# A change to a kernel

A Trainium2 kernel in raw Bass. Each change is traced through the code before it is run; then its result is given, and at the end why.

## The inputs

From the reference program:

~~~python
D_MODEL = 1024
BATCH = 1
SEQ = 256
DEPTH = 2
MIX_WIDTH = D_MODEL
ATT_WIDTH = MIX_WIDTH // 2
FOURIER_WIDTH = MIX_WIDTH - ATT_WIDTH
N_HEADS = 8
HEAD_DIM = ATT_WIDTH // (2 * N_HEADS)
V_HEAD_DIM = 2 * HEAD_DIM
N_FGROUPS = 4
FGROUP_DIM = FOURIER_WIDTH // N_FGROUPS
IN_COLS = 3 * ATT_WIDTH + FOURIER_WIDTH
D_FF = ((8 * D_MODEL + 3 * 256 - 1) // (3 * 256)) * 256
Q_BLOCK = 128
LN_EPS = 1e-5
SUBLN_EPS = 1e-5
ALPHA = (2.0 * DEPTH) ** 0.25
BETA = (8.0 * DEPTH) ** -0.25
LAMBDA_STD = 0.1
DEPTH_2 = 1
N_ATTN_HEADS = 8
HEAD_DIM_2 = 64
ATTN_WIDTH = N_ATTN_HEADS * HEAD_DIM_2
N_CONV_GROUPS = 8
CONV_GROUP_DIM = 64
CONV_WIDTH = N_CONV_GROUPS * CONV_GROUP_DIM
CONV_KSIZE = 3
D_FF_2 = 2816
N_SUBLAYERS = 3
N_MOD = 3
EPS = 1e-6
FFN_RES_WEIGHT = 0.5
MIX_IN_WIDTH = 3 * CONV_WIDTH + 3 * ATTN_WIDTH + 2 * D_MODEL
_drawn_inputs = setup_inputs
def setup_inputs(seed=0):
    out = dict(first_inputs(seed))
    for name, value in second_inputs(seed + 1).items():
        if name != "x":
            out[name + "_2"] = value
    return out
def setup_inputs(seed=0):
    import zlib
    import numpy as np
    out = dict(_drawn_inputs(seed))
    spreads = {}
    factors = {'ln_in_g': 4.515,
     'ln_in_b': 3.253,
     'lam_params': 4.548,
     'subln_g': 8.0,
     'b_f': 8.0,
     'ln1_g': 3.511,
     'ln1_b': 3.409,
     'ln2_g': 3.604,
     'ln2_b': 3.498,
     'norm1_g_2': 8.0,
     'norm2_g_2': 7.262,
     'b_merge_2': 8.0,
     'norm3_g_2': 64.0,
     'final_g_2': 7.961,
     'w_attn_out_2': 3.144}
    for name, (base, spread) in spreads.items():
        noise = np.random.default_rng([zlib.crc32(name.encode()), seed]).standard_normal(out[name].shape)
        drawn = base * np.exp(spread * noise) if base else spread * noise
        out[name] = __import__('jax').numpy.asarray(drawn.astype(out[name].dtype))
    for name, factor in factors.items():
        out[name] = (out[name] * factor).astype(out[name].dtype)
    return out
~~~

## The kernel

This version passes the check below. Parts that the changes do not touch are left out, as marked.

~~~python
import math
from contextlib import ExitStack
import numpy as np
import concourse.bass as bass
from concourse import mybir
F32 = mybir.dt.float32
F32R = mybir.dt.float32r
ALU = mybir.AluOpType
ACT = mybir.ActivationFunctionType
AX_X = mybir.AxisListType.X
P = 128
S = 256
D = 1024
# ... lines 14 to 18 left out
VD = 64
GROUPS = 4
# ... lines 21 to 31 left out
SHIFT_SCALE = 2 * KT
HALF = 512
# ... lines 34 to 39 left out
LNI_G, LNI_B, C_COL, B_ADA, NORM_G, B_MERGE, CONV_W = 0, 8, 16, 24, 96, 120, 136
# ... lines 41 to 45 left out
COS = S // 2 + 1
HUGE = 3.0e38
V0, V1, Q0, K0, Q1, K1, U0, U1, O0, G0 = 0, 1, 2, 3, 4, 5, 6, 7, 8, 12
def fused_blocks(nc, x, stream, ada, w_f, layer_params, common_params, rows, consts32, out):
    with ExitStack() as ctx:
        def sb(name, shape, dt=F32):
            return ctx.enter_context(nc.sbuf_tensor(name, shape, dt))
        def sem(name):
            return ctx.enter_context(nc.semaphore(name))
# ... lines 55 to 67 left out
        wf = [sb(f"wf{l}", [P, GROUPS, P]) for l in range(DEPTH)]
        tables = sb("tables", [P, 2, GROUPS * P])
# ... lines 70 to 83 left out
        def view(n, **dims):
            at = used[0]
            used[0] += n
            assert used[0] <= WORK
            return work[:, at:at + n]
        gate_act = view(2 * S)
        hidden = view(2 * S)
        ffn_end = used[0]
        used[0] = ffn_end
        qT = view(4 * S).rearrange("p (k n) -> p k n", k=4)
        kT = view(4 * S).rearrange("p (k n) -> p k n", k=4)
# ... lines 95 to 97 left out
        gate_rest = view(2 * S)
        up_sum = view(2 * S)
        used[0] = attn_end
        u_s = view(GROUPS * S).rearrange("p (g n) -> p g n", g=GROUPS)
        heads_at = used[0]
        spectrum = view(2 * GROUPS * P).rearrange("p (f n) -> p f n", f=2)
        y_full = view(2 * S).rearrange("p (b n) -> p b n", b=2)
        used[0] = heads_at
        probs = view(3 * 4 * S).rearrange("p (b c m n) -> p b c m n", b=3, c=2, m=2)
        gate_sums = work[:, used[0]:used[0] + D]
        on_s = view(2 * 2 * S).rearrange("p (f m n) -> p f m n", f=2, m=2)
        lam_prod = view(2 * HD)
        v_at = used[0]
# ... lines 111 to 117 stand in the diff
        ada_raw = work[:, attn_end:attn_end + KT * ADA_COLS].rearrange("p (k n) -> p k n", k=KT)
        used[0] = attn_end
        gate_b = view(4 * S).rearrange("p (k n) -> p k n", k=4)
        gate_c = view(4 * S).rearrange("p (k n) -> p k n", k=4)
        branch = work[:, attn_end:attn_end + KT * S].rearrange("p (k n) -> p k n", k=KT)
        vpad = view(4 * (S + 2)).rearrange("p (k n) -> p k n", k=4)
        conv_y = view(4 * S).rearrange("p (k n) -> p k n", k=4)
# ... lines 125 to 128 left out
        soft = [view(384), view(384), view(384)]
        soft_hi = [buf[:, :, :].rearrange("p k n -> p (k n)")[:, 0:384] for buf in (hid_hi, hid_hi2)]
        soft_lo = [buf[:, :, :].rearrange("p k n -> p (k n)")[:, 0:384] for buf in (hid_lo, hid_lo2)]
        log_a = view(4 * 384).rearrange("p (b n) -> p b n", b=4)
# ... lines 133 to 137 left out
        dft_cos, dft_sin = c32[:, DFT_S:DFT_S + COS], c32[:, DFT_S + COS:DFT_S + S]
# ... lines 139 to 155 left out
        y_bias = small[:, 132:136]
        offset = small[:, 128:129]
        banks = ctx.enter_context(nc.psum_tensor("bank", [P, 8, 512], F32))
        B = [banks[:, i, :] for i in range(8)]
# ... lines 160 to 207 left out
        left_summed = sem("left_summed")
# ... lines 209 to 255 left out
        mix_a_hi = sem("mix_a_hi")
        mix_a_ready = sem("mix_a_ready")
        folded_ready = sem("folded_ready")
        first_done = sem("first_done")
        y_bias_ready = sem("y_bias_ready")
        spectrum_done = sem("spectrum_done")
# ... lines 262 to 267 stand in the diff
        z_done = sem("z_done")
        soft_step = sem("soft_step")
        soft_raw = sem("soft_raw")
        tri_ready = sem("tri_ready")
        soft_hi_ready = sem("soft_hi_ready")
        soft_ready = sem("soft_ready")
# ... lines 274 to 296 left out
        def chunk(tiles, slot, kt):
            return tiles[slot][:, :].rearrange("p (k n) -> p k n", k=kt)
        def back(n):
            return n if n < 2 * DEPTH else n - 1
        def half_of(n, m):
            return 2 * n + m if n not in (4, 5) else 4 + n + 2 * m
# ... lines 303 to 309 stand in the diff
        def landed(t, j):
            return 16 * (t + (j // SLOTS + 1))
        MIX_T = (DEPTH * LAYER_CHUNKS + 3 * FT) // SLOTS
        FFN1_T = DEPTH * LAYER_CHUNKS // SLOTS
        assert LAYER_CHUNKS % SLOTS == 0 and (3 * FT) % SLOTS == 0
        LT = LAYER_CHUNKS // SLOTS
# ... lines 316 to 345 left out
        def _(pool):
# ... lines 347 to 355 left out
            def residual_stream(n, chunks):
# ... lines 357 to 365 left out
                for b in range(4):
                    cols = slice(b % 2 * HALF, (b % 2 + 1) * HALF)
                    pool.wait_ge(h_scaled, 4 * n + b + 1)
                    nc.gpsimd.tensor_tensor(h[:, b // 2, cols], h[:, b // 2, cols], gain_rows[:, 1, cols], ALU.add)\
# ... lines 370 to 415 left out
        def _(pe):
# ... lines 417 to 425 left out
            def projection(t, j, bank, xh, xl, ks=range(KT), order=tuple(range(KT)), natural=False, before=None):
# ... lines 427 to 429 left out
                for i in ks:
# ... lines 431 to 433 left out
                    for n in range(2):
                        cols = slice(n * P, (n + 1) * P)
                        if natural:
                            last = passes(bank[:, n * S:(n + 1) * S], wh[:, k, :], wl[:, k, :], xh[:, k, cols],
                                          xl[:, k, cols], True, i == 0 and n == 0, i == KT - 1)
                        else:
                            last = passes(bank[:, n * S:(n + 1) * S], wh[:, k, cols], wl[:, k, cols], xh[:, k, :],
# ... lines 441 to 541 left out
            def last_to_residual(n, t, j, sources, before=lambda k: None, between=lambda: None, spare=None):
# ... lines 543 to 546 left out
                if spare is None:
# ... lines 548 to 551 left out
                to_residual(t, j, sources[0], True, banks=(3,), part=left, out=spare[:, left])
                to_residual(t, j + 1, sources[1], False, banks=(3,), stop=True, part=left, out=spare[:, left],
                            done=left_done)
                pe.wait_ge(left_added, HALVED.index(n) + 1)
# ... lines 556 to 587 left out
            def last_downs(n, t, j, step):
                def between():
                    pe.wait_ge(hid_ready, step + 2)
                    if n in HALVED:
                        pe.wait_ge(gate_ready, step + 2)
                pe.wait_ge(hid_ready, step + 1)
                last_to_residual(n, t, j, ((hid_hi, hid_lo, (0, 1)), (hid_hi2, hid_lo2, (0, 1))), between=between,
                                 spare=B[0] if n in HALVED else None)
# ... lines 596 to 614 left out
            def left_read(n, c):
                if c == 1:
                    pe.wait_ge(left_summed, HALVED.index(n) + 1)
            def sum_gates(f, pair, free=lambda c: None):
                for c in range(2):
                    free(c)
                    at = SHIFT_SCALE * P + c * HALF
                    nc.tensor.matmul(pair[c][:, :], ones, ada_acc[:, at:at + HALF], start=True, stop=True)\
# ... lines 623 to 645 left out
            for l in range(DEPTH):
# ... lines 647 to 658 left out
                def transpose_a(h):
                    bank = B[3] if h < 4 else B[0]
                    if h >= 1:
                        pe.wait_ge(aT_ready, 8 * l + h)
                    for m in range(2):
                        pe.wait_ge(a_ready, 16 * l + (2 * h + m + 1))
                        for kk in range(2):
                            last = nc.tensor.transpose(bank[:, kk * S + m * P:kk * S + (m + 1) * P],
                                                       probs[:, h % 3, 0, m, kk * P:(kk + 1) * P], ident)
                    last.then_inc(aT_done, 1)
                def values(h):
                    pe.wait_ge(aT_ready, 8 * l + (h + 1))
                    bank = B[2 + h // 4]
                    for m in range(2):
                        at = m * S + h % 4 * VD
                        for kk in range(2):
                            last = nc.tensor.matmul(bank[:, at:at + VD], aT_s[:, h % 2, kk, m * P:(m + 1) * P],
# ... lines 676 to 685 left out
                def first_token(g):
                    last = nc.tensor.matmul(B[2][:, g:g + 1], tables[:, 0, g * P:(g + 1) * P], u_s[:, g, 0:1],
                                            start=True, stop=True, skip_group_check=True)
                    if g == GROUPS - 1:
                        last.then_inc(first_done, 1)
                def fourier_features(f):
                    pe.wait_ge(folded_ready, 4 * l + 2 * f + 2)
                    for g in (2 * f, 2 * f + 1):
                        for c in range(2):
                            at = (2 * (g % 2) + c) * P
                            last = nc.tensor.matmul(B[f][:, at:at + P], folded[:, c, g, :],
# ... lines 697 to 699 left out
                def fourier_tokens(f):
                    pe.wait_ge(spectrum_kept, 2 * l + f + 1)
                    bank = B[2] if f == 0 else B[0]
                    if f == 0:
                        pe.wait_ge(y_bias_ready, l + 1)
                    for g in range(2):
                        for table, c, n in ((dft_cos, 0, COS), (dft_sin, 1, S - COS)):
                            at, of = g * S + c * COS, (2 * g + c) * P
                            last = nc.tensor.matmul(bank[:, at:at + n], spectrum[:, f, of:of + P], table, start=True,
# ... lines 709 to 717 left out
                def mixed_tile(k):
                    if k >= 4:
                        pe.wait_ge(mix_f_ready, 4 * l + (k - 3))
                    else:
                        pe.wait_ge(mix_a_ready, 2 * l + (k // 2 + 1))
                def mixed_row(i, tile, banks=range(4)):
                    to_residual(t, O0 + i, (mix_hi, mix_lo, (tile - tile % 2, tile - tile % 2 + 1)), i == 0,
                                mixed_tile, rows=(tile % 2,), banks=banks,
# ... lines 726 to 788 left out
                for g in range(GROUPS):
                    first_token(g)
                fourier_features(0)
                fourier_features(1)
                mixed_row(1, 2)
                fourier_tokens(0)
# ... lines 795 to 805 stand in the diff
                else:
                    pe.wait_ge(tables_kept, 4)
                ffn(t, G0, l, 2 * l + 1, True)
            sum_gates(1, B[0:2], lambda c: pe.wait_ge(gate_ready, FT * DEPTH))
            sum_shifts(1)
            transposes(5)
# ... lines 812 to 830 left out
            def remainders(h):
# ... lines 832 to 836 left out
                bank = B[4 + h % 2]
                for i, part in enumerate((soft_hi[h % 2], soft_lo[h % 2])):
                    nc.tensor.matmul(bank[:, 0:384], tri_r[:, :], part, start=i == 0, stop=False,
                                     skip_group_check=True)
                    last = nc.tensor.matmul(bank[:, P:S], ones_r[:, :], part[:, S:S + P], start=False, stop=i == 1,
                                            skip_group_check=True)
                last.then_inc(rem_done, 1)
            def values2(p):
                if p >= 2:
                    pe.wait_ge(o2_ready, p - 1)
                bank = B[6 + p % 2]
                for i, (cols, moving) in enumerate(((slice(0, S), slice(0, S)), (slice(P, S), slice(S, S + P)))):
                    for u in range(2):
# ... lines 850 to 852 left out
                        last = nc.tensor.matmul(bank[u * VD:(u + 1) * VD, cols], v_mix[:, i, h * VD:(h + 1) * VD],
# ... lines 854 to 866 left out
            for j in range(6, 13):
                bank = B[j % 2]
# ... lines 869 to 877 left out
                projection(t, j, bank, x_hi, x_lo, ks=range(0, 4))
# ... lines 879 to 884 left out
                projection(t, j, bank, x_hi, x_lo, ks=range(4, 8))
# ... lines 886 to 919 left out
            last_to_residual(7, t, 26, ((x_hi, x_lo, (4, 5)), (x_hi, x_lo, (6, 7))), merged, spare=B[1])
# ... lines 921 to 925 left out
        def _(act):
            def split(t, j, first=False):
# ... lines 928 to 930 left out
                nc.scalar.activation(w_hi[j % SLOTS][:, :], raw[j % SLOTS][:, :], ACT.Copy).then_inc(hi_ready, 1)
            def split_half(t, j, half):
# ... lines 933 to 936 left out
                last = nc.scalar.activation(w_hi[j % SLOTS][:, cols], raw[j % SLOTS][:, cols], ACT.Copy)
                if half == 1:
                    last.then_inc(hi_ready, 1)
            def input_full(n, gain, shift, ks=range(KT)):
                for k in ks:
                    act.wait_ge(transposed, 4 * back(n) + k // 2 + 1)
                    source = XT[k // 2][:, k % 2 * S:(k % 2 + 1) * S]
                    if k == 0:
                        nc.scalar.activation(x_hi[:, 0, :], source, ACT.Identity, bias=shift(0), scale=gain(0))\
# ... lines 946 to 949 left out
                    nc.scalar.activation(x_full[:, k % 4, :], source, ACT.Identity, bias=shift(k), scale=gain(k))\
                        .then_inc(x_full_ready, 1)
                    if k >= CASTS:
                        act.wait_ge(x_full_ready, 7 * back(n) + k)
                        nc.scalar.activation(x_hi[:, k, :], x_full[:, k % 4, :], ACT.Copy).then_inc(last_hi_ready, 1)
            def first_scaled(n):
# ... lines 956 to 959 left out
                for b in range(2):
                    cols = slice(b * HALF, (b + 1) * HALF)
                    if n < 4:
                        if n > 0:
                            act.wait_ge(summed, 4 * (n - 1) + b + 1)
                        nc.scalar.activation(z[:, 0, cols], h[:, 0, cols], ACT.Identity, bias=offset,
                                             scale=inv_root[:, 0:1]).then_inc(first_z_ready, 1)
                    else:
                        act.wait_ge(squares_done, b + 1)
                        nc.scalar.activation(z[:, 0, cols], h[:, 0, cols], ACT.Copy, scale=inv_root[:, 0:1])\
                            .then_inc(first_z_ready, 1)
            def sums_of_squares(n, banks=range(4)):
                for b in banks:
                    cols = slice(b % 2 * HALF, (b % 2 + 1) * HALF)
                    if b == 3 and n in HALVED:
                        act.wait_ge(left_summed, HALVED.index(n) + 1)
# ... lines 976 to 984 left out
            def ffn(t, j, f, final=False):
                def gate_rest_out(t, j):
                    act.wait_ge(chunk_done, 3 * t + (j + 1))
                    nc.scalar.activation(gate_rest.rearrange("p (a n) -> p a n", a=2), GATE[:, :, S:2 * S], ACT.Copy)\
# ... lines 989 to 993 left out
                def up_rest_out(t, j, n):
                    act.wait_ge(chunk_done, 3 * t + (j + 2))
                    act.wait_ge(hidden_ready, n)
                    nc.scalar.activation(up_sum.rearrange("p (a n) -> p a n", a=2), UP[:, :, S:2 * S], ACT.Copy)\
                        .then_inc(up_rest_kept, 1)
                def hidden_hi(n, out=hid_hi):
                    act.wait_ge(hidden_ready, n + 1)
                    nc.scalar.activation(out[:, :, :].rearrange("p k n -> p (k n)"), hidden, ACT.Copy)\
# ... lines 1002 to 1019 left out
                nc.scalar.activation(up_sum.rearrange("p (a n) -> p a n", a=2), UP[:, :, S:2 * S], ACT.Copy)\
# ... lines 1021 to 1041 left out
            def keep_shift_rows(f):
                act.wait_ge(shifts_reduced, QUARTERS * (f + 1))
                nc.scalar.activation(shift_rows, SHIFTS, ACT.Copy).then_inc(shift_rows_kept, 1)
            def keep_gate_sums(f, pair):
                if f > 0:
                    act.wait_ge(gates_kept, 2 * f)
                for c in range(2):
                    act.wait_ge(gates_reduced, 2 * f + c + 1)
                    nc.scalar.activation(gate_sums[:, c * HALF:(c + 1) * HALF], pair[c][:, :], ACT.Copy)\
# ... lines 1051 to 1058 left out
            def first_quarter(q):
# ... lines 1060 to 1064 left out
                nc.scalar.activation(w_hi[0][:, cols], raw[0][:, cols], ACT.Copy)\
# ... lines 1066 to 1069 left out
            for l in range(DEPTH):
                t = LT * l
                def keep_tokens(j, out):
                    act.wait_ge(chunk_done, 3 * t + (j + 1))
                    for m in range(2):
                        nc.scalar.activation(out[:, m, :], B[m][:, :], ACT.Copy).then_inc(proj_evac, 1)
                def keep_fourier(j):
                    f = j - U0
                    act.wait_ge(chunk_done, 3 * t + (j + 1))
                    nc.scalar.activation(u_s[:, 2 * f:2 * f + 2, :], B[1][:, :].rearrange("p (g n) -> p g n", g=2),
                                         ACT.Copy).then_inc(proj_evac, 1)
                def keep_query(j):
                    act.wait_ge(chunk_done, 3 * t + (j + 1))
                    for n in range(2):
                        k, bank = (n, B[2]) if j == Q0 else (n + 2, B[0])
                        last = nc.scalar.activation(qT[:, k, :], bank[:, n * S:(n + 1) * S], ACT.Copy,
                                                    scale=c32[:, Q_SCALE + k:Q_SCALE + k + 1])
                    last.then_inc(proj_evac, 1)
                def keep_key(j):
                    act.wait_ge(chunk_done, 3 * t + (j + 1))
                    half, bank = (0, B[3]) if j == K0 else (1, B[0])
                    nc.scalar.activation(kT[:, 2 * half:2 * half + 2, :],
                                         bank[:, :].rearrange("p (m n) -> p m n", m=2), ACT.Copy)\
                        .then_inc(proj_evac, 1)
                def keep_tables(l, pair):
                    for c in range(2):
                        act.wait_ge(tables_done, 2 * l + c + 1)
                        nc.scalar.activation(tables[:, c, :], pair[c][:, :], ACT.Copy).then_inc(tables_kept, 1)
                def exps(h, maps=range(2)):
                    for c in maps:
                        act.wait_ge(biased, 16 * l + 2 * h + c + 1)
                        for m in range(2):
                            p = probs[:, h % 3, c, m, :]
                            last = nc.scalar.activation(p, p, ACT.Exp, bias=neg_max[:, h % 3, c, m:m + 1], scale=-1.0,
                                                        accum_out=sums[:, h, c, m:m + 1])
                        last.then_inc(probs_ready, 1)
                def keep_aT(h):
                    bank = B[3] if h < 4 else B[0]
                    act.wait_ge(aT_done, 8 * l + (h + 1))
                    if h >= 2:
                        act.wait_ge(o_done, 8 * l + (h - 1))
                    nc.scalar.activation(aT_s[:, h % 2, :, :].rearrange("p k n -> p (k n)"), bank[:, :], ACT.Copy)\
                        .then_inc(aT_ready, 1)
                def keep_spectrum(f):
                    act.wait_ge(spectrum_done, 2 * l + f + 1)
# ... lines 1115 to 1124 stand in the diff
                def head_squares(f):
                    act.wait_ge(o_done, 8 * l + 4 * f + 4)
                    nc.scalar.activation(on_s[:, f, :, :].rearrange("p m n -> p (m n)"), B[2 + f][:, :], ACT.Square)\
                        .then_inc(osq_done, 1)
                def mix_attention(f):
                    act.wait_ge(onT_done, 2 * l + (f + 1))
                    nc.scalar.activation(mix_hi[:, 2 * f:2 * f + 2, :],
                                         B[2 + f][:, :].rearrange("p (e n) -> p e n", e=2), ACT.Copy,
# ... lines 1133 to 1192 left out
                keep_fourier(U1)
                head_squares(1)
                split(t, 10)
                mix_attention(1)
                keep_spectrum(0)
                keep_spectrum(1)
                split(t, 11)
                keep_cosines(0)
                keep_cosines(1)
                mix_fourier(0)
                mix_fourier(1)
                split(t, 12)
                mix_fourier(2)
                mix_fourier(3)
                first_scaled(2 * l + 1)
                split(t, 13)
                if l > 0:
                    keep_gate_sums(l - 1, B[0:2])
                else:
# ... lines 1212 to 1234 left out
            for j in range(6):
                act.wait_ge(chunk_done, 3 * t + j + 1)
                if j < 2:
                    if j == 1:
                        for m in range(2):
                            nc.scalar.activation(v_mix[:, m, :], B[m][:, :], ACT.Copy).then_inc(proj_evac, 1)
# ... lines 1241 to 1246 left out
                nc.scalar.activation(out, QK_PAIRS[j][:, :, S:2 * S], ACT.Copy, scale=scale).then_inc(proj_evac, 1)
                split(t, j + 3)
            def log1p_exp(h):
# ... lines 1250 to 1257 left out
                nc.scalar.activation(buf, buf, ACT.Ln, bias=1.0).then_inc(soft_step, 1)
            def soft_round(h):
# ... lines 1260 to 1262 left out
                nc.scalar.activation(soft_hi[h % 2], soft[h % 3], ACT.Copy).then_inc(soft_hi_ready, 1)
# ... lines 1264 to 1266 left out
            def heads_hi(p):
                act.wait_ge(o2_done, 2 * p + 2)
                nc.scalar.activation(mix_hi[:, p, :], B[6 + p % 2][:, 0:S], ACT.Copy).then_inc(o2_hi, 1)
            def conv_round(n):
                act.wait_ge(conv_step, 4 * n + 4)
                nc.scalar.activation(mix_hi[:, 4 + n, :], conv_y[:, n, :], ACT.Copy).then_inc(conv_hi, 1)
            nc.scalar.preload_act_table_set("natural_log_exp_and_others")
            for c in range(7):
# ... lines 1275 to 1280 left out
                if c < 4:
                    act.wait_ge(chunk_done, 3 * t + j + 1)
                    out = (gate_b if j < 8 else gate_c)[:, 2 * (j % 2):2 * (j % 2) + 2, :]
                    nc.scalar.activation(out, B[j % 2][:, :].rearrange("p (m n) -> p m n", m=2), ACT.Copy)\
# ... lines 1285 to 1295 left out
            for j in range(12, 20):
                tiles = (sig_a, sig_b)[(j - 12) // 4][:, 2 * (j % 4):2 * (j % 4) + 2, :]
                act.wait_ge(chunk_done, 3 * t + j + 1)
                nc.scalar.activation(tiles, PAIRS[(j - 11) % 4][:, :, S:2 * S], ACT.Copy).then_inc(gate_half_kept, 1)
                split(t, j + 3)
                act.wait_ge(gate_half_summed, j - 11)
                for n in range(2):
                    at = B_MERGE + 8 * ((j - 12) // 4) + 2 * (j % 4) + n
                    last = nc.scalar.activation(tiles[:, n, :], tiles[:, n, :], ACT.Sigmoid, bias=cp[:, at:at + 1])
# ... lines 1305 to 1307 left out
            for j in range(22, 24):
                if j == 22:
                    split(t, j + 3)
                for q in range(2):
                    p = 2 * (j - 22) + q
                    act.wait_ge(merged_done, p + 1)
                    nc.scalar.activation(x_hi[:, 2 * p:2 * p + 2, :], branch[:, 2 * p:2 * p + 2, :], ACT.Copy)\
# ... lines 1315 to 1330 left out
        def _(dve):
            def split(t, j):
                dve.wait_ge(hi_ready, 3 * t + (j + 1))
                nc.vector.tensor_tensor(w_lo[j % SLOTS][:, :], raw[j % SLOTS][:, :],
                                        w_hi[j % SLOTS][:, :].bitcast(F32), ALU.subtract).then_inc(lo_ready, 1)
            def split_part(t, j, first, end):
                cols = slice(first * (CH // 4), end * (CH // 4))
                dve.wait_ge(hi_ready, 3 * t + (j + 1))
                last = nc.vector.tensor_tensor(w_lo[j % SLOTS][:, cols], raw[j % SLOTS][:, cols],
                                               w_hi[j % SLOTS][:, cols].bitcast(F32), ALU.subtract)
# ... lines 1341 to 1346 left out
            LEFT, RIGHT = slice(HALF, HALF + S), slice(HALF + S, D)
# ... lines 1348 to 1352 left out
            def layer_stats(n, b):
                m = b // 2
                if n in HALVED and m == 1:
# ... lines 1356 to 1361 left out
                if b % 2 == 1:
                    dve.wait_ge(bn_done, 4 * n + b + 1)
                    if n in HALVED and m == 1:
                        dve.wait_ge(left_measured, HALVED.index(n) + 1)
                    nc.vector.bn_aggr(moments[:, m, :], groups.rearrange("p a s -> p (a s)")).then_inc(moments_ready, 1)
                    dve.wait_ge(moments_ready, 2 * n + m + 1)
                    nc.vector.tensor_scalar(spread[:, m:m + 1], moments[:, m, 1:2], LN_EPS, None, ALU.add)\
                        .then_inc(spread_ready, 1)
            def layer_residual(n, chunks, banks=range(4), between=lambda: None):
                dve.wait_ge(h_ready, 4 * n)
                halves = n in HALVED
                at = HALVED.index(n) if halves else 0
                if halves:
                    dve.wait_ge(chunk_done, chunks - 2)
                    nc.vector.scalar_tensor_tensor(h[:, 1, LEFT], h[:, 1, LEFT], ALPHA, RES[3][:, 0:S], ALU.mult,
                                                   ALU.add).then_inc(left_added, 1)
                for b in banks:
                    tokens, cols = b // 2, slice(b % 2 * HALF, (b % 2 + 1) * HALF)
# ... lines 1380 to 1386 stand in the diff
                        cols = RIGHT
                    bank_summed(n, b, chunks)
                    nc.vector.scalar_tensor_tensor(h[:, tokens, cols], h[:, tokens, cols], ALPHA,
                                                   RES[b][:, HALF - (cols.stop - cols.start):HALF], ALU.mult,
                                                   ALU.add).then_inc(summed, 1)
# ... lines 1392 to 1400 left out
            def layer_scaled(n):
                dve.wait_ge(inv_root_ready, 2 * n + 2)
                for b, start, stop in LAST_Z:
                    nc.vector.tensor_scalar(piece_of(z, b, start, stop), piece_of(h, b, start, stop), moments[:, 1, 0:1],
                                            inv_root[:, 1:2], ALU.subtract, ALU.mult).then_inc(z_ready, 1)
            def gated_residual(n, chunks):
                i = n - 6
                factor = 1.0 if i == 1 else 0.5
                halves = n in HALVED
                at = HALVED.index(n) if halves else 0
                def gated_left(source, step, done):
                    nc.vector.scalar_tensor_tensor(z[:, 1, LEFT], source, factor, gate_rows[:, i, LEFT], ALU.mult,
                                                   ALU.mult).then_inc(left_gated, 1)
                    dve.wait_ge(left_gated, 2 * (n - 6) + step)
                    nc.vector.tensor_tensor(h[:, 1, LEFT], h[:, 1, LEFT], z[:, 1, LEFT], ALU.add).then_inc(done, 1)
# ... lines 1416 to 1418 left out
                for b in range(4):
                    cols = slice(b % 2 * HALF, (b % 2 + 1) * HALF)
                    if b == 3 and halves:
                        dve.wait_ge(left_done, at + 1)
                        dve.wait_ge(left_added, at + 1)
                        gated_left(B[1 if n == 7 else 0][:, 0:S], 2, left_summed)
# ... lines 1425 to 1431 left out
                    nc.vector.tensor_tensor(h[:, b // 2, cols], h[:, b // 2, cols], z[:, b // 2, cols], ALU.add)\
# ... lines 1433 to 1435 left out
            def sum_of_squares(n, m):
                if m == 1 and n in HALVED:
                    at = HALVED.index(n)
                    dve.wait_ge(left_squared, n - 5)
                    dve.wait_ge(squares_done, 4 * (n - 5) + 3)
                    nc.vector.scalar_tensor_tensor(partial, squares[:, 2:3], RMS_EPS, left_square, ALU.add, ALU.add)\
# ... lines 1442 to 1444 left out
                    nc.vector.tensor_scalar(spread[:, 1:2], partial, squares[:, 3:4], None, ALU.add)\
# ... lines 1446 to 1448 left out
                nc.vector.tensor_scalar(spread[:, m:m + 1], squares[:, 2 * m:2 * m + 1], squares[:, 2 * m + 1:2 * m + 2],
                                        RMS_EPS, ALU.add, ALU.add).then_inc(spread_ready, 1)
# ... lines 1451 to 1457 left out
            def rms_norm(n, t, j):
                if n == 5:
                    split_part(t, j, 0, 1)
                else:
                    rms_scaled(n, 0, (1,) if n in HALVED else (0, 1))
                sum_of_squares(n, 1)
                rms_scaled(n, 1)
            def first_row(n, gain, shift):
# ... lines 1466 to 1468 left out
                nc.vector.tensor_scalar(x_full[:, 0, :], COPY[:, 0:S], gain, shift, ALU.mult, ALU.add)\
# ... lines 1470 to 1472 left out
                nc.vector.tensor_tensor(x_lo[:, 0, :], x_full[:, 0, :], x_hi[:, 0, :].bitcast(F32), ALU.subtract)\
                    .then_inc(x_ready, 1)
            def input_split(n, ks):
                for k in ks:
# ... lines 1477 to 1482 left out
                    nc.vector.tensor_tensor(x_lo[:, k, :], x_full[:, k % 4, :], x_hi[:, k, :].bitcast(F32),
                                            ALU.subtract).then_inc(x_ready, 1)
# ... lines 1485 to 1487 left out
            def keep_shifts(f):
                dve.wait_ge(shifts_turned, f + 1)
                nc.vector.tensor_tensor(mods[:, MODS * f:MODS * f + SHIFT_SCALE].rearrange("p (g c) -> p g c", g=QUARTERS),
                                        SHIFTS.rearrange("p (c g r) -> p g c r", g=QUARTERS, r=HD)[:, :, :, 0],
                                        cp[:, B_ADA + MODS * f:B_ADA + MODS * f + SHIFT_SCALE]
                                        .rearrange("p (g c) -> p g c", g=QUARTERS), ALU.add).then_inc(ada_kept, 1)
                dve.wait_ge(ada_kept, f + 1)
                nc.vector.scalar_tensor_tensor(gains[:, f, :], mods[:, MODS * f + KT:MODS * f + 2 * KT], 1.0,
                                               cp[:, NORM_G + KT * f:NORM_G + KT * f + KT], ALU.add, ALU.mult)\
                    .then_inc(mods_step, 1)
            def keep_gates(f):
                dve.wait_ge(gate_rows_landed, 48)
                for c in range(2):
                    dve.wait_ge(gate_sums_kept, 2 * f + c + 1)
                    row = gate_rows[:, f, c * HALF:(c + 1) * HALF]
                    nc.vector.tensor_tensor(row, gate_sums[:, c * HALF:(c + 1) * HALF], row, ALU.add)\
                        .then_inc(gates_kept, 1)
            def ffn(t, j, f, with_ada, final=False):
                def gate_summed(n):
                    dve.wait_ge(gate_rest_kept, n + 1)
                    rest = gate_rest.rearrange("p (a n) -> p a n", a=2)
                    nc.vector.tensor_tensor(rest, GATE[:, :, 0:S], rest, ALU.add).then_inc(gate_ready, 1)
                def after_up(n, first=False):
                    dve.wait_ge(up_rest_kept, n + 1)
                    rest = up_sum.rearrange("p (a n) -> p a n", a=2)
                    nc.vector.tensor_tensor(rest, UP[:, :, 0:S], rest, ALU.add).then_inc(up_ready, 1)
# ... lines 1514 to 1518 left out
                def hidden_lo(n, hi=hid_hi, lo=hid_lo):
                    dve.wait_ge(hidden_ready, n + 1)
                    dve.wait_ge(hid_hi_ready, n + 1)
                    nc.vector.tensor_tensor(lo[:, :, :].rearrange("p k n -> p (k n)"), hidden,
                                            hi[:, :, :].rearrange("p k n -> p (k n)").bitcast(F32), ALU.subtract)\
                        .then_inc(hid_ready, 1)
                def ada_tile(i):
# ... lines 1526 to 1529 left out
                    for k in range(1, KT):
                        dve.wait_ge(ada_step, KT * a + k)
                        nc.vector.scalar_tensor_tensor(acc, ada_raw[:, k, :], c_act[:, k:k + 1], acc, ALU.mult,
                                                       ALU.add).then_inc(ada_step, 1)
# ... lines 1534 to 1579 left out
            for l in range(DEPTH):
                t = LT * l
                layer_scaled(2 * l)
                if l == 0:
# ... lines 1584 to 1587 left out
                    nc.vector.tensor_tensor(w_lo[0][:, 0:CH // 2], raw[0][:, 0:CH // 2],
                                            w_hi[0][:, 0:CH // 2].bitcast(F32), ALU.subtract).then_inc(first_half_lo, 1)
                    dve.wait_ge(hi_ready, 1)
                    nc.vector.tensor_tensor(w_lo[0][:, CH // 2:], raw[0][:, CH // 2:],
                                            w_hi[0][:, CH // 2:].bitcast(F32), ALU.subtract).then_inc(lo_ready, 1)
# ... lines 1593 to 1601 left out
                def add_bias(h):
                    for c in range(2):
# ... lines 1604 to 1607 left out
                        for m in range(2):
                            last = nc.vector.tensor_tensor_reduce(
                                out=probs[:, h % 3, c, m, :], in0=SCORES[u][:, m * S:(m + 1) * S], in1=dist[:, m, :],
                                scale=2.0 ** -(h + 1), scalar=HUGE, op0=ALU.add, op1=ALU.min,
                                accum_out=neg_max[:, h % 3, c, m:m + 1])
                        last.then_inc(biased, 1)
                def combine(h):
# ... lines 1615 to 1620 left out
                    for m in range(2):
                        nc.vector.scalar_tensor_tensor(probs[:, h % 3, 0, m, :], probs[:, h % 3, 1, m, :],
                                                       ratios[:, m:m + 1], probs[:, h % 3, 0, m, :], ALU.mult,
                                                       ALU.add).then_inc(a_ready, 1)
                def fold(f):
# ... lines 1626 to 1628 left out
                    for c, op in ((0, ALU.add), (1, ALU.subtract)):
                        nc.vector.tensor_tensor(folded[:, c, g, :], u_s[:, g, 1:P + 1], u_s[:, g, S - 1:P - 1:-1], op)\
                            .then_inc(folded_ready, 1)
                def bias_columns():
                    dve.wait_ge(first_done, l + 1)
# ... lines 1634 to 1651 stand in the diff
                    nc.vector.tensor_tensor(mix_lo[:, 4 + g, :], y_full[:, g % 2, :], mix_hi[:, 4 + g, :].bitcast(F32),
                                            ALU.subtract).then_inc(mix_f_ready, 1)
                def head_variance(f):
                    at = 4 * l + 2 * f
                    s0 = sums[:, 4 * f:4 * f + 4, 0, :].rearrange("p h m -> p m h")
# ... lines 1657 to 1662 left out
                    dve.wait_ge(head_step, at + 2)
                    nc.vector.tensor_tensor(head_var[:, f, :], head_ms[:, f, :], head_eps[:, f, :], ALU.add)\
# ... lines 1665 to 1671 left out
                def mix_attention(f):
                    dve.wait_ge(mix_a_hi, 2 * l + (f + 1))
                    nc.vector.scalar_tensor_tensor(mix_lo[:, 2 * f:2 * f + 2, :],
                                                   B[2 + f][:, :].rearrange("p (e n) -> p e n", e=2), subg,
                                                   mix_hi[:, 2 * f:2 * f + 2, :].bitcast(F32), ALU.mult,
                                                   ALU.subtract).then_inc(mix_a_ready, 1)
# ... lines 1678 to 1691 left out
                nc.vector.tensor_scalar(neg_lam, lam_exp[:, 1:2], lam_exp[:, 0:1], lp[l][:, LAM_INIT:LAM_INIT + 1],
                                        ALU.subtract, ALU.subtract).then_inc(neg_lam_ready, 1)
# ... lines 1694 to 1743 left out
            def last_rows(m):
                for b in (2 * m, 2 * m + 1):
                    nc.vector.scalar_tensor_tensor(tile_of(z, b), tile_of(h, b), moments[:, m, 0:1],
                                                   gain_rows[:, 0, b % 2 * HALF:(b % 2 + 1) * HALF], ALU.subtract,
                                                   ALU.mult).then_inc(y_ready, 1)
                dve.wait_ge(inv_root_ready, half_of(4, m) + 1)
                for b in (2 * m, 2 * m + 1):
                    dve.wait_ge(y_ready, b + 1)
                    nc.vector.scalar_tensor_tensor(tile_of(h, b), tile_of(z, b), inv_root[:, m:m + 1],
                                                   gain_rows[:, 1, b % 2 * HALF:(b % 2 + 1) * HALF], ALU.mult,
                                                   ALU.add).then_inc(h_ready, 1)
# ... lines 1755 to 1774 left out
            def qk_sum(j):
# ... lines 1776 to 1778 left out
                nc.vector.scalar_tensor_tensor(out, QK_PAIRS[j][:, :, 0:S], scale, out, ALU.mult, ALU.add)\
                    .then_inc(qk_summed, 1)
            def gate_sum(j):
                dve.wait_ge(gate_half_kept, j - 11)
                tiles = (sig_a, sig_b)[(j - 12) // 4][:, 2 * (j % 4):2 * (j % 4) + 2, :]
                nc.vector.tensor_tensor(tiles, PAIRS[(j - 11) % 4][:, :, 0:S], tiles, ALU.add)\
# ... lines 1785 to 1801 left out
            def softplus(h):
# ... lines 1803 to 1805 left out
                nc.vector.scalar_tensor_tensor(soft[h % 3], log_a[:, h % 4, :], 0.0, remain[:, h % 2, :], ALU.max,
                                               ALU.add).then_inc(soft_raw, 1)
            def log_sigmoid(h):
                nc.vector.scalar_tensor_tensor(log_a[:, h % 4, :], log_a[:, h % 4, :], 0.0, remain[:, h % 2, :],
                                               ALU.min, ALU.subtract).then_inc(log_sig_ready, 1)
            def soft_low(h):
                dve.wait_ge(soft_hi_ready, h + 1)
                nc.vector.tensor_tensor(soft_lo[h % 2], soft[h % 3], soft_hi[h % 2].bitcast(F32), ALU.subtract)\
                    .then_inc(soft_ready, 1)
            def subtract_remainder(h):
                dve.wait_ge(rem_done, h + 1)
                dve.wait_ge(log_sig_ready, h + 1)
                nc.vector.tensor_tensor(log_a[:, h % 4, :], log_a[:, h % 4, :], B[4 + h % 2][:, 0:384],
                                        ALU.subtract).then_inc(log_a_ready, 1)
            def heads_lo(p):
                dve.wait_ge(o2_hi, p + 1)
                nc.vector.tensor_tensor(mix_lo[:, p, :], B[6 + p % 2][:, 0:S], mix_hi[:, p, :].bitcast(F32),
                                        ALU.subtract).then_inc(o2_ready, 1)
            def conv(i):
# ... lines 1825 to 1831 left out
                for n in (2 * i, 2 * i + 1):
# ... lines 1833 to 1835 left out
                    for w in (1, 2):
                        dve.wait_ge(conv_step, 4 * n + w)
                        nc.vector.scalar_tensor_tensor(y, vpad[:, n, w:w + S], tap[w], y, ALU.mult, ALU.add)\
# ... lines 1839 to 1861 left out
            for n in range(4):
                dve.wait_ge(conv_hi, n + 1)
                nc.vector.tensor_tensor(mix_lo[:, 4 + n, :], conv_y[:, n, :], mix_hi[:, 4 + n, :].bitcast(F32),
                                        ALU.subtract).then_inc(conv_ready, 1)
# ... lines 1866 to 1877 left out
            for j, banks in ((22, B[6:8]), (23, B[0:2])):
# ... lines 1879 to 1884 left out
                for q in range(2):
# ... lines 1886 to 1888 left out
                    nc.vector.tensor_tensor(branch[:, 2 * p:2 * p + 2, :], branch[:, 2 * p:2 * p + 2, :],
                                            sig_b[:, 2 * p:2 * p + 2, :], ALU.add).then_inc(merged_done, 1)
                for q in range(2):
# ... lines 1892 to 1894 left out
                    nc.vector.tensor_tensor(x_lo[:, 2 * p:2 * p + 2, :], branch[:, 2 * p:2 * p + 2, :],
                                            x_hi[:, 2 * p:2 * p + 2, :].bitcast(F32), ALU.subtract)\
# ... lines 1897 to 1931 left out
def _consts():
# ... lines 1933 to 1943 left out
    table = np.concatenate([np.cos(angle)[:, 0:COS], np.sin(angle)[:, 1:COS - 1]], 1) / math.sqrt(S)
    c32[:, DFT_S:DFT_S + S] = table[1:P + 1]
    c32[P - 1, DFT_S:DFT_S + COS] /= 2.0
    c32[P - 1, DFT_S + COS:DFT_S + S] = 0.0
# ... lines 1948 to 1955 left out
def kernel(**inputs):
# ... lines 1957 to 1978 left out
    for l in range(DEPTH):
        lam_init = 0.8 - 0.6 * math.exp(-0.3 * l)
        rows = a["lam_params"][l]
        for at, v in ((LN1_G, a["ln1_g"][l]), (LN1_B, a["ln1_b"][l]), (LN2_G, a["ln2_g"][l]),
                      (LN2_B, a["ln2_b"][l]), (B_F, a["b_f"][l])):
            layer_params[l, :, at:at + v.size // P] = _columns(v)
# ... lines 1985 to 2012 left out
~~~

## The check

Each version is built for the chip and then run in the instruction-level simulator with its race detector on. The run must end, and the outputs must be finite and agree with the reference within bounds. A version can fail by a data race, a semaphore race, a deadlock, NaN or inf, wrong values, a read of memory that it has not written, or a refusal by the build. The simulator fills memory that was never written with NaN and refuses most reads of bytes that still belong to an earlier tile.

## Change 1, to the kernel above

~~~diff
--- before.py
+++ after.py
@@ -111,7 +111,6 @@
         v_s = view(2 * ATT).rearrange("p (m n) -> p m n", m=2)
         used[0] = v_at
         folded = view(2 * GROUPS * P).rearrange("p (c g n) -> p c g n", c=2, g=GROUPS)
-        cosines = view(GROUPS * COS).rearrange("p (g n) -> p g n", g=GROUPS)
         aT_s = work[:, 0:4 * S].rearrange("p (b k n) -> p b k n", b=2, k=2)
         shift_rows = hidden
         ada_acc = work[:, ffn_end:ffn_end + ADA_STEPS * ADA_COLS]
@@ -262,6 +261,7 @@
         spectrum_kept = sem("spectrum_kept")
         y_done = sem("y_done")
         cosines_kept = sem("cosines_kept")
+        mirrored = sem("mirrored")
         y_full_ready = sem("y_full_ready")
         mix_f_hi = sem("mix_f_hi")
         mix_f_ready = sem("mix_f_ready")
@@ -303,7 +303,7 @@
         FIRST_Z = {0: 0, 1: 1, 2: 2, 3: 3, 5: 4}
         Z_MADE = {0: 0, 1: 3, 2: 6, 3: 9, 4: 12, 5: 12, 6: 15, 7: 20}
         LAST_Z = ((2, 0, S), (2, S, HALF), (3, 0, HALF))
-        HALVED = (2, 6, 7, 8)
+        HALVED = (1, 2, 3, 6, 7, 8)
         CASTS = KT - 2
         QUARTERS = P // HD
         assert SHIFT_SCALE == QUARTERS * (HALF // P)
@@ -795,11 +795,12 @@
                 fourier_tokens(1)
                 mixed_row(1, 3)
                 last_to_residual(2 * l + 1, t, O0 + 2, ((mix_hi, mix_lo, (4, 5)), (mix_hi, mix_lo, (6, 7))),
-                                 mixed_tile)
+                                 mixed_tile, spare=B[3])
                 if l > 0:
                     sum_gates(l - 1, B[0:2])
                 else:
                     fourier_tables(1, B[0:2])
+                pe.wait_ge(left_summed, 2 * l + 1)
                 transposes(2 * l + 1)
                 if l > 0:
                     pe.wait_ge(gate_sums_kept, 2 * l)
@@ -1115,10 +1116,13 @@
                     nc.scalar.activation(spectrum[:, f, :], B[f][:, :], ACT.Copy).then_inc(spectrum_kept, 1)
                 def keep_cosines(f):
                     act.wait_ge(y_done, 2 * l + f + 1)
+                    act.wait_ge(y_bias_ready, l + 1)
                     bank = B[2] if f == 0 else B[0]
-                    nc.scalar.activation(cosines[:, 2 * f:2 * f + 2, :],
-                                         bank[:, :].rearrange("p (g n) -> p g n", g=2)[:, :, 0:COS], ACT.Copy)\
-                        .then_inc(cosines_kept, 1)
+                    for g in (2 * f, 2 * f + 1):
+                        if g >= 2:
+                            act.wait_ge(mix_f_ready, 4 * l + g - 1)
+                        nc.scalar.activation(y_full[:, g % 2, 0:COS], bank[:, g % 2 * S:g % 2 * S + COS], ACT.Identity,
+                                             bias=y_bias[:, g:g + 1]).then_inc(cosines_kept, 1)
                 def mix_fourier(g):
                     act.wait_ge(y_full_ready, 4 * l + (g + 1))
                     nc.scalar.activation(mix_hi[:, 4 + g, :], y_full[:, g % 2, :], ACT.Copy).then_inc(mix_f_hi, 1)
@@ -1380,7 +1384,7 @@
                     if b == 3 and halves:
                         dve.wait_ge(left_done, at + 1)
                         dve.wait_ge(left_added, at + 1)
-                        nc.vector.tensor_tensor(h[:, 1, LEFT], h[:, 1, LEFT], B[0][:, 0:S], ALU.add)\
+                        nc.vector.tensor_tensor(h[:, 1, LEFT], h[:, 1, LEFT], (B[0] if n == 2 else B[3])[:, 0:S], ALU.add)\
                             .then_inc(left_summed, 1)
                         dve.wait_ge(left_summed, at + 1)
                         nc.vector.bn_stats(bn_halves[:, 1, :], h[:, 1, LEFT]).then_inc(left_measured, 1)
@@ -1634,18 +1638,13 @@
                     nc.vector.scalar_tensor_tensor(y_bias, B[2][:, 0:GROUPS], S ** -0.5, lp[l][:, B_F:B_F + GROUPS],
                                                    ALU.mult, ALU.add).then_inc(y_bias_ready, 1)
                 def unfold(g):
-                    bank, at = B[2] if g < 2 else B[0], g % 2 * S
-                    y, bias = y_full[:, g % 2, :], y_bias[:, g:g + 1]
-                    dve.wait_ge(cosines_kept, 2 * l + g // 2 + 1)
-                    if g >= 2:
-                        dve.wait_ge(mix_f_ready, 4 * l + g - 1)
-                    dve.wait_ge(y_bias_ready, l + 1)
-                    nc.vector.tensor_scalar(y[:, 0:COS:P], cosines[:, g, 0:COS:P], bias, None, ALU.add)
-                    sines = at + COS
-                    nc.vector.scalar_tensor_tensor(y[:, 1:P], cosines[:, g, 1:P], bias,
-                                                   bank[:, sines:sines + P - 1], ALU.add, ALU.add)
-                    nc.vector.scalar_tensor_tensor(y[:, COS:S], cosines[:, g, P - 1:0:-1], bias,
-                                                   bank[:, sines + P - 2:sines - 1:-1], ALU.add, ALU.subtract)\
+                    bank, sines = B[2] if g < 2 else B[0], g % 2 * S + COS
+                    y = y_full[:, g % 2, :]
+                    dve.wait_ge(cosines_kept, 4 * l + g // 2 * 2 + 2)
+                    nc.vector.tensor_tensor(y[:, COS:S], y[:, P - 1:0:-1], bank[:, sines + P - 2:sines - 1:-1],
+                                            ALU.subtract).then_inc(mirrored, 1)
+                    dve.wait_ge(mirrored, 4 * l + g + 1)
+                    nc.vector.tensor_tensor(y[:, 1:P], y[:, 1:P], bank[:, sines:sines + P - 1], ALU.add)\
                         .then_inc(y_full_ready, 1)
                 def mix_fourier(g):
                     dve.wait_ge(mix_f_hi, 4 * l + (g + 1))
~~~

### Trace

1. Hunks in order.
 - View list: `cosines` goes; `folded` stays last in its region.
 - Semaphores: `mirrored` is new.
 - `HALVED` goes from (2, 6, 7, 8) to (1, 2, 3, 6, 7, 8).
 - PE: `last_to_residual(2 * l + 1, ...)` gets `spare=B[3]`, and a wait on `left_summed` at 2l+1 comes before `transposes(2 * l + 1)`.
 - ACT `keep_cosines(f)`: writes `y_full[:, g % 2, 0:COS]` with bias `y_bias`, one `cosines_kept` increment per group, new waits on `y_bias_ready` and, for g >= 2, on `mix_f_ready`.
 - DVE `layer_residual`: left piece from B[0] if n == 2, else B[3].
 - DVE `unfold(g)`: two `tensor_tensor` operations on `y_full` and a sine bank, ordered by `mirrored`; its own waits on `y_bias_ready` and `mix_f_ready` go.

2. View removal. `cosines` held 4*129 = 516 words per partition after `folded`. `used[0]` is reset to `attn_end` soon after, and the lines between have fixed starts. The total only falls. The printed users of `cosines` were `keep_cosines` and `unfold`, both rewritten.

3. `HALVED` indices. n=1,2,3,6,7,8 give 0..5. Do literal counts break? `left_squared` uses n-5 and `left_gated` uses 2*(n-6), neither taken from the tuple, and both serve n >= 6 only. `left_added`, `left_summed`, `left_done` and `left_measured` use index+1 in the printed lines. The new PE wait is 1 at l=0 (n=1, index 0) and 3 at l=1 (n=3, index 2). The counts agree. Parts of `layer_stats` and `bank_summed` are left out.

4. Spare bank. For n=1 and n=3 PE writes B[3][:, 0:S] and DVE reads `(B[0] if n == 2 else B[3])`, so the same bank. `last_downs` uses B[0] only for n=2, 6, 8. Does an attention reader still hold B[3]? ACT and DVE `mix_attention(1)` read it. DVE increments `mix_a_ready` to 2l+2 after the ACT one through `mix_a_hi`, and `mixed_tile` for tile 2 waits 2l+2 in `mixed_row(1, 2)`, earlier on PE. DVE reading B[3] while PE fills B[0:2] touches other banks, and the added `left_summed` wait guards later transposes. This closes on the printed lines.

5. Operands in `keep_cosines`. ACT reads PSUM columns 0..128 (even g) or 256..384 (odd g), 129 values, into 129 SBUF words with a [P,1] bias. `y_bias` is written by DVE `bias_columns`, and the ACT wait on `y_bias_ready` at l+1 covers it. ACT may read PSUM and write SBUF fp32.

6. First overwrite of `y_full`. It lies at `heads_at` + 1024, inside `probs` slot 1, map 0. The last user there is head 7: `transpose_a(7)` on PE. `y_done` comes from later PE matmuls; the Trainium skill's TensorE page states that MATMULs complete in program order, so the overwrite follows that read. No race in this place.

7. `unfold` arithmetic. For g=0: sines = 129; y[129:256] is 127 words, y[127:0:-1] is 127 words, bank 255 down to 129 is 127 words. For g=3: sines = 256+129 = 385, and 385+126 = 511 stays inside the bank. Source and destination halves of y are disjoint. The second operation writes y[1:128], which the first read; `mirrored` at 4l+g+1 separates them. Each operation has one PSUM input. Sign: minus for the mirror, plus for the direct half, as before. Word 0 and word 128 come from ACT with bias only. Values agree.

8. `cosines_kept` counts. ACT adds one per g, 4 per layer. `unfold` waits 4l + g//2*2 + 2: g=0 and 1 want 2, g=2 and 3 want 4 at l=0. The counts are reachable if ACT gets through all four groups.

9. Can ACT get through them? The call order on ACT, unchanged by the diff, is `keep_cosines(0)`, `keep_cosines(1)`, `mix_fourier(0)`, `mix_fourier(1)`, `split(t, 12)`, `mix_fourier(2)`, `mix_fourier(3)`. Run l=0.
 - `keep_cosines(0)`: waits `y_done` 1 and `y_bias_ready` 1; g=0 and g=1 skip the slot wait; `cosines_kept` reaches 2.
 - DVE `unfold(0)` passes at 2, and `y_full_ready` reaches 1. Group 1 can follow if DVE's order allows.
 - `keep_cosines(1)`: waits `y_done` 2, then at g=2 executes `act.wait_ge(mix_f_ready, 4 * l + g - 1)` = 1.

10. Who brings `mix_f_ready` to 1? The printed increment is on DVE `mix_fourier(0)`, the subtraction into `mix_lo[:, 4 + g, :]`. It is preceded by `dve.wait_ge(mix_f_hi, 4 * l + (g + 1))` = 1. `mix_f_hi` is incremented by ACT `mix_fourier(0)`, which stands after `keep_cosines(1)` on the same ACT stream. ACT waits for DVE, and DVE waits for an ACT instruction behind the blocked wait.

11. Could the stream get round it? The Trainium skill's page on hangs names an unsatisfiable set of semaphore waits as a cause; ScalarE's queue is strict FIFO on the TensorE page, so the later activation does not overtake. The ACT list from `keep_fourier(U1)` through `split(t, 13)` is printed without a gap, so no `mix_fourier(0)` sits between the two cosine calls. In the old code the same wait stood in DVE `unfold(2)`, where ACT was free to run `mix_fourier(0)`; moving it to ACT ahead of that call closes the cycle.

12. What else stops. PE needs `mix_f_ready` in `mixed_tile` for tiles 4 to 7 and stays blocked, so `last_to_residual(1, ...)` and the whole B[3] path of step 4 are never completed.

13. Weighing. The halved residual, the bank choice, the arithmetic and the slot overwrite of groups 0 and 1 hold on the printed lines. The cycle `mix_f_ready` → `mix_f_hi` → ACT order is met in layer 0 on every schedule, before any output. The forecast is a deadlock.

Verdict before the run: it deadlocks (chance of passing: 2 in 100).

### Result

The version deadlocked.

~~~text
DeadlockException: Deadlock detected!
simulate(): machine quiescent with 56 timeline(s) still parked — deadlock:
  core 0 I-154: parked on SemWait { wait: SyncWait { sync_type: semaphore, id: 143, ant_name: Some("spread_ready"), wait_mode: sem_ge_imm, wait_value: Some(3), wait_reg: None }, receive_overhead_ns: 35 }
  core 0 I-5068: parked on SemWait { wait: SyncWait { sync_type: semaphore, id: 207, ant_name: Some("mix_f_ready"), wait_mode: sem_ge_imm, wait_value: Some(1), wait_reg: None }, receive_overhead_ns: 8 }
  core 0 I-6387: parked on SemWait { wait: SyncWait { sync_type: semaphore, id: 206, ant_name: Some("mix_f_hi"), wait_mode: sem_ge_imm, wait_value: Some(1), wait_reg: None }, receive_overhead_ns: 7 }
[cut]
~~~

## Trying a fix

Step 10 found it: I-5068, at `mix_f_ready` 1, is ACT in `keep_cosines(1)`; I-6387, at `mix_f_hi` 1, is DVE `mix_fourier(0)`. Groups 0 and 1 must be rounded first. The paired count could close a second cycle at group 3, so `unfold(2)` should need only group 2.

~~~diff
--- before.py
+++ after.py
@@ -1122,4 +1122,6 @@
                         if g >= 2:
                             act.wait_ge(mix_f_ready, 4 * l + g - 1)
+                        if g == 3:
+                            act.wait_ge(y_full_ready, 4 * l + 3)
                         nc.scalar.activation(y_full[:, g % 2, 0:COS], bank[:, g % 2 * S:g % 2 * S + COS], ACT.Identity,
                                              bias=y_bias[:, g:g + 1]).then_inc(cosines_kept, 1)
@@ -1203,8 +1205,8 @@
                 split(t, 11)
                 keep_cosines(0)
-                keep_cosines(1)
                 mix_fourier(0)
                 mix_fourier(1)
                 split(t, 12)
+                keep_cosines(1)
                 mix_fourier(2)
                 mix_fourier(3)
@@ -1641,5 +1643,5 @@
                     bank, sines = B[2] if g < 2 else B[0], g % 2 * S + COS
                     y = y_full[:, g % 2, :]
-                    dve.wait_ge(cosines_kept, 4 * l + g // 2 * 2 + 2)
+                    dve.wait_ge(cosines_kept, 4 * l + max(g + 1, 2))
                     nc.vector.tensor_tensor(y[:, COS:S], y[:, P - 1:0:-1], bank[:, sines + P - 2:sines - 1:-1],
                                             ALU.subtract).then_inc(mirrored, 1)
~~~

ACT now rounds groups 0 and 1 before it overwrites their slots. `unfold(2)` passes at 4l+3, and group 3 waits for `y_full_ready` 4l+3, so ACT and DVE do not read B[0] together. `split(t, 12)` goes first in case DVE needs it early. The main risk is the halved residual for n=1 and n=3, whose helper lines are partly left out and which the deadlock kept from running. Chance of passing: 77 in 100.

The patched version passed the check.

The run confirms that the cycle is gone; the patched version was not run on a chip. The patch cures it by moving one call: `keep_cosines(1)` now stands behind the two `mix_fourier` calls that it depends on. The new count hedges against a DVE order that is left out of the print. In change 1 `unfold(2)` waited for group 3's cosine copy; under the new count it does not, and the group 3 wait turns that order round, so that ACT and DVE do not read B[0] at the same time. Neither of these two was tested alone. "is ACT in `keep_cosines(1)`" is only likely: PE's `mixed_tile` can wait for the same value.

## Why change 1 failed

The rule comes from the code: a wait cannot precede, on its own stream, the instruction on which its increment depends. Before the change the slot wait stood in DVE's `unfold(2)`, leaving ACT free to round the groups before it. A chip would hang too (not run); the Trainium skill's hang page lists unsatisfiable semaphore waits.

The trace in hindsight. The forecast was right, and by the real cause; steps 9 to 11 decided it. Step 4 closed on "the printed lines", although the definition of `RES` and parts of `last_to_residual` are left out, so it rested partly on unseen code. The patched version keeps `spare=B[3]`, the six entries of `HALVED`, the `y_full` overwrite and the mirrored arithmetic, and passes, which settles the doubts about them in the simulator; on a chip they are not run. The paired count of step 8 is not kept.

To carry over. When a change adds a wait to an engine's stream or moves one there, follow the awaited increment back to its first cause and check that no link stands later than the wait on that engine's own stream.
